# A change to a kernel

A Trainium2 kernel in Tile. Each change is traced through the code before it is run; then its result is given, and at the end why.

## The inputs

From the reference program:

~~~python
D_MODEL = 2048
BATCH = 1
SEQ = 256
DEPTH = 2
CHUNK = 64
N_GROUPS = 4
W_G = D_MODEL // N_GROUPS
D_MIX = N_GROUPS * W_G
GMLP_BLOCK = 128
GMLP_HEADS = 4
GMLP_HEAD_DIM = W_G // GMLP_HEADS
MLA_NOPE = 128
MLA_ROPE = 64
MLA_V = 128
MLA_HEADS = W_G // MLA_V
Q_LORA = 3 * D_MODEL // 16
KV_LORA = D_MODEL // 8
ROPE_THETA = 10000.0
Q_BLOCK = 128
SCONV_K = 3
CONF_K = 31
D_FF = 11 * D_MODEL // 4
FFN_K = 3
LN_EPS = 1e-5
RMS_EPS = 1e-6
ALPHA = (2.0 * DEPTH) ** 0.25
BETA = (8.0 * DEPTH) ** -0.25
IN_WIDTHS = (2 * W_G, Q_LORA, KV_LORA, MLA_ROPE, W_G, W_G, W_G, 2 * W_G)
IN_COLS = sum(IN_WIDTHS)
IN_SPLITS = tuple(sum(IN_WIDTHS[:i + 1]) for i in range(len(IN_WIDTHS) - 1))
kernel_name = "hybrid_headgroup_streaming_encoder"
_drawn_inputs = setup_inputs
def setup_inputs(seed: int = 0) -> dict:
    key = jax.random.key(seed)
    ks = jax.random.split(key, 32)
    L = DEPTH
    def nrm(k, shape, scale):
        return jax.random.normal(k, shape, jnp.float32) * scale
    return {
        "x": nrm(ks[0], (BATCH, SEQ, D_MODEL), 1.0),
        "c": nrm(ks[1], (BATCH, D_MODEL), 1.0),
        "w_mod": nrm(ks[2], (L, D_MODEL, 6 * D_MODEL), 0.5 * D_MODEL ** -0.5),
        "b_mod": nrm(ks[3], (L, 6 * D_MODEL), 0.01),
        "w_in": nrm(ks[4], (L, D_MODEL, IN_COLS), D_MODEL ** -0.5),
        "gmlp_ln_g": 1.0 + nrm(ks[5], (L, W_G), 0.02),
        "gmlp_ln_b": nrm(ks[6], (L, W_G), 0.02),
        "gmlp_w_s": nrm(ks[7], (L, GMLP_HEADS, GMLP_BLOCK, GMLP_BLOCK), GMLP_BLOCK ** -0.5),
        "gmlp_b_s": nrm(ks[8], (L, GMLP_HEADS, GMLP_BLOCK), 0.02),
        "mla_q_norm": 1.0 + nrm(ks[9], (L, Q_LORA), 0.02),
        "mla_w_uq": nrm(ks[10], (L, Q_LORA, MLA_HEADS * (MLA_NOPE + MLA_ROPE)), Q_LORA ** -0.5),
        "mla_kv_norm": 1.0 + nrm(ks[11], (L, KV_LORA), 0.02),
        "mla_w_ukv": nrm(ks[12], (L, KV_LORA, MLA_HEADS * (MLA_NOPE + MLA_V)), KV_LORA ** -0.5),
        "sconv_w": nrm(ks[13], (L, SCONV_K, W_G), SCONV_K ** -0.5),
        "conf_w_dw": nrm(ks[14], (L, CONF_K, W_G), CONF_K ** -0.5),
        "conf_b_dw": nrm(ks[15], (L, W_G), 0.02),
        "conf_ln_g": 1.0 + nrm(ks[16], (L, W_G), 0.02),
        "conf_ln_b": nrm(ks[17], (L, W_G), 0.02),
        "w_out": nrm(ks[18], (L, D_MIX, D_MODEL), BETA * D_MIX ** -0.5),
        "post_mix_g": 1.0 + nrm(ks[19], (L, D_MODEL), 0.02),
        "post_mix_b": nrm(ks[20], (L, D_MODEL), 0.02),
        "ffn_w_up": nrm(ks[21], (L, D_MODEL, 2 * D_FF), D_MODEL ** -0.5),
        "ffn_w_conv": nrm(ks[22], (L, FFN_K, D_FF), FFN_K ** -0.5),
        "ffn_b_conv": nrm(ks[23], (L, D_FF), 0.02),
        "ffn_w_down": nrm(ks[24], (L, D_FF, D_MODEL), BETA * D_FF ** -0.5),
        "post_ffn_g": 1.0 + nrm(ks[25], (L, D_MODEL), 0.02),
        "post_ffn_b": nrm(ks[26], (L, D_MODEL), 0.02),
    }
def setup_inputs(seed=0):
    import zlib
    import numpy as np
    out = dict(_drawn_inputs(seed))
    spreads = {}
    factors = {'b_mod': 4.303,
     'gmlp_ln_g': 8.0,
     'gmlp_ln_b': 8.0,
     'gmlp_b_s': 8.0,
     'mla_q_norm': 8.0,
     'mla_kv_norm': 8.0,
     'conf_b_dw': 8.0,
     'conf_ln_g': 8.0,
     'conf_ln_b': 8.0,
     'ffn_b_conv': 7.922}
    for name, (base, spread) in spreads.items():
        noise = np.random.default_rng([zlib.crc32(name.encode()), seed]).standard_normal(out[name].shape)
        drawn = base * np.exp(spread * noise) if base else spread * noise
        out[name] = __import__('jax').numpy.asarray(drawn.astype(out[name].dtype))
    for name, factor in factors.items():
        out[name] = (out[name] * factor).astype(out[name].dtype)
    return out
~~~

## The kernel

This version passes the check below. Parts that the changes do not touch are left out, as marked.

~~~python
from contextlib import ExitStack
import concourse.bass as bass
import concourse.tile as tile
from concourse import mybir
from concourse._compat import with_exitstack
F32 = mybir.dt.float32
F32R = mybir.dt.float32r
AF = mybir.ActivationFunctionType
ALU = mybir.AluOpType
AX = mybir.AxisListType
P = 128
D = 2048
S = 256
DEPTH = 2
W_G = 512
KT = D // P
D_FF = 5632
NF = D_FF // P
Q_LORA = 384
KV_LORA = 256
HEADS = 4
IN_COLS = 4288
C_UV, C_Q, C_SB, C_SC, C_AG = 0, 1024, 1728, 2240, 3264
ALPHA = (2.0 * DEPTH) ** 0.25
LN_EPS = 1e-5
RMS_EPS = 1e-6
ATT_SCALE = 192.0 ** -0.5
# ... lines 28 to 39 stand in the diff
MODS_AHEAD = 3
BATCHES = ((0, 4), (4, 4), (8, 4), (12, 4))
FEED_US, BLOCK_US, LEAD_US = 2.7, 0.432, 6.0
UQ_ORDER = [h * 192 + c for h in range(4) for c in range(128)] + [h * 192 + 128 + c for h in range(4) for c in range(64)]
PARAMS = 16 + 2 * (96 + 153 + 176)
class Packed:
    def __init__(self, nc, name, size):
        self.flat = nc.dram_tensor(f"in_{name}_dram", (size,), F32, kind="ExternalInput").ap()
        self.size, self.at, self.plan = size, 0, []
    def take(self, width, cut):
        at = self.at
        self.at += P * width
        assert self.at <= self.size
        self.plan.append((at, width, cut))
        return self.flat[at : at + P * width].rearrange("(p c) -> p c", p=P)
    def array(self, a):
        import numpy as np
        assert self.at == self.size == a.size
        flat = np.empty(self.size, np.float32)
        for at, width, cut in self.plan:
            flat[at : at + P * width] = cut(a).reshape(-1)
        return flat
def rows_of(l, k0, nk, c0, width):
    return lambda a: a[l, k0 * P : (k0 + nk) * P, c0 : c0 + width].reshape(nk, P, width).transpose(1, 0, 2)
@with_exitstack
def encoder_kernel(ctx: ExitStack, tc: tile.TileContext, A: dict, consts: bass.AP, out: bass.AP):
    nc = tc.nc
    pe, act, dve, pool = nc.tensor, nc.scalar, nc.vector, nc.gpsimd
    keep = ctx.enter_context(tc.tile_pool(name="keep", bufs=1))
    rawp = ctx.enter_context(tc.tile_pool(name="rawp", bufs=4))
    splitp = ctx.enter_context(tc.tile_pool(name="splitp", bufs=4))
    tmpp = ctx.enter_context(tc.tile_pool(name="tmpp", bufs=4))
    actp = ctx.enter_context(tc.tile_pool(name="actp", bufs=10))
    slotp = ctx.enter_context(tc.tile_pool(name="slotp", bufs=11))
    smallp = ctx.enter_context(tc.tile_pool(name="smallp", bufs=2))
    accp = ctx.enter_context(tc.tile_pool(name="accp", bufs=6, space=bass.MemoryType.PSUM))
    gatep = ctx.enter_context(tc.tile_pool(name="gatep", bufs=2))
# ... lines 77 to 88 left out
    def ident_act(o, i, scale, bias):
        return act.activation(out=o, in_=i, func=AF.Identity, scale=scale, bias=bias)
    def slot(name, dtype=F32):
        return slotp.tile([P, 1024], dtype, tag="slot", name=name)
    cst = keep.tile([P, 1024], F32, name="cst")
# ... lines 94 to 122 left out
        ps = acc_tile("ps_c")
        mm(ps, ones[0:1, :], crow[0:1, i * 512 : (i + 1) * 512], True, True)
        act.activation(out=crep[:, i * 512 : (i + 1) * 512], in_=ps, func=AF.Silu)
    at = [16 + l * 425 for l in range(DEPTH)]
    bcol = [par[:, at[l] : at[l] + 96] for l in range(DEPTH)]
    PM = [par[:, at[l] + 96 : at[l] + 249] for l in range(DEPTH)]
    PF = [par[:, at[l] + 249 : at[l] + 425] for l in range(DEPTH)]
    def plus_one(l, *ms):
        for m in ms:
            b = bcol[l][:, m * KT : (m + 1) * KT]
            dve.tensor_scalar(out=b, in0=b, scalar1=1.0, scalar2=None, op0=ALU.add)
    plus_one(0, SCALE_M)
    def rest_of_constants():
        nc.sync.dma_start(out=par[:, 112:PARAMS], in_=A["params"][:, 112:PARAMS])
        nc.sync.dma_start(out=cst[:, 128:1024], in_=consts[:, 128:1024])
        plus_one(0, SCALE_F, GATE_M, GATE_F)
        plus_one(1, SCALE_M, SCALE_F, GATE_M, GATE_F)
# ... lines 140 to 142 left out
    order_dep = mybir.DependencyInfo(mybir.DependencyClass.NoSync, mybir.DependencyReason.DATA)
    def mod_block(l, m, kt, col):
        raw = raw_tile("wmod")
        c0 = m * D + kt * P
        nc.sync.dma_start(out=raw, in_=A["w_mod"].take(D, lambda a: a[l, :, c0 : c0 + P].T))
        i = dve.scalar_tensor_tensor(
            out=raw, in0=raw, scalar=1.0, in1=crep, op0=ALU.mult, op1=ALU.mult, accum_out=col
# ... lines 150 to 154 left out
    GATES = [(l, m) for l in range(DEPTH) for m in (GATE_M, GATE_F)]
    chores = []
    def chore():
        if chores and chores[0]():
            chores.pop(0)
# ... lines 160 to 166 left out
    def column_steps(l, m, k0=0, k1=KT):
        if k0 == 0:
            columns[(l, m)] = [keep.tile([P, KT], F32, name=f"{n}_{l}_{m}") for n in ("sums", "mod")]
        sums, cols = columns[(l, m)]
        for kt in range(k0, k1):
            last_step[0] = mod_block(l, m, kt, sums[:, kt : kt + 1]).ins.name
            if kt == k1 - 1:
                dve.tensor_tensor(
                    out=cols[:, k0:k1], in0=sums[:, k0:k1], in1=bcol[l][:, m * KT + k0 : m * KT + k1], op=ALU.add
                )
                for j in range(k0, k1):
                    MOD[(l, m, j)] = cols[:, j : j + 1]
                if m in (GATE_M, GATE_F) and k1 == KT:
                    chores.extend(gate_rows(l, m, cols))
                if (l, m) == (0, SHIFT_F) and k1 == KT:
# ... lines 182 to 188 stand in the diff
        late["row"] = gatep.tile([P, D], F32, tag="gate", name="late_row")[:, : (KT - LATE) * P]
        pool.dma_start(out=late["row"], in_=line.rearrange("p k -> (p k)").partition_broadcast(P))
# ... lines 191 to 197 stand in the diff
                part = raw[:, h * n : (h + 1) * n]
                dve.scalar_tensor_tensor(
                    out=part, in0=part, scalar=1.0, in1=late["row"], op0=ALU.mult, op1=ALU.mult,
# ... lines 201 to 213 stand in the diff
            rows = keep.tile([KT, P], F32, tag="rows", name=f"rows_{l}_{m}")
            act.copy(rows, ps[0:KT, 0:P])
            nc.scalar.dma_start(out=line, in_=rows)
            return True
        def spread():
            if GATES.index((l, m)) > len(closed) + 1:
                return False
            g = gatep.tile([P, D], F32, tag="gate", name=f"gate_{l}_{m}")
            nc.sync.dma_start(out=g, in_=line.rearrange("k c -> (k c)").partition_broadcast(P))
            GATE[(l, m)] = g
            return True
# ... lines 225 to 231 stand in the diff
    def phase(l, name):
        pace["phase"] = name
        pace["rate"] = RATES[l][name]
    def pump():
        pace["credit"] += pace["rate"]
        while pace["credit"] >= 1.0:
            pace["credit"] -= 1.0
            next(mods, None)
    def need(l, m):
        rows = m in (GATE_M, GATE_F)
        last = LATE - 1 if (l, m) == (0, SHIFT_F) else KT - 1
        while (l, m) not in GATE if rows else (l, m, last) not in MOD:
            if rows and (l, m, KT - 1) in MOD:
                before = len(chores)
                chore()
                assert len(chores) < before
            else:
                assert next(mods, "end") != "end"
    pending = []
    postponed = []
    background = []
    def flush():
        while pending:
            pending.pop(0)()
    def drain_background():
        while background:
            background.pop(0)()
    def stream(load, products, bg=0):
        item = load()
        flush()
        pending.append(lambda: products(item))
# ... lines 263 to 268 stand in the diff
        if n > 0:
            hold[kind][1] = n - 1
            tc.add_manual_dep(i.ins, name, order_dep, reason="the norm is what the next products wait for")
    exact_turn = [0]
    def weights(w, k0, nk, c0, width, exact=False, spare=0):
        w, l = w
        n = nk * width
        if exact:
            parts, per = [], min(nk, max(1, 1024 // width))
            for k in range(0, nk, per):
                if spare:
                    r = slot("wexact")
# ... lines 281 to 285 left out
                nc.sync.dma_start(out=r[:, :m], in_=w.take(m, rows_of(l, k0 + k, per, c0, width)))
                for j in range(per):
                    parts.append((r[:, j * width : (j + 1) * width], None))
            return parts
        raw = raw_tile("wraw")
        nc.sync.dma_start(out=raw[:, :n], in_=w.take(n, rows_of(l, k0, nk, c0, width)))
        per = max(1, 1024 // width)
        parts = []
        for k in range(0, nk, per):
            m = per * width
            if k < spare:
                hi, lo = slot("thi", F32R), slot("tlo", F32R)
            else:
                hi = splitp.tile([P, 1024], F32R, tag="whi", name="whi")
                lo = splitp.tile([P, 1024], F32R, tag="wlo", name="wlo")
            r = raw[:, k * width : k * width + m]
            held(act.copy(hi[:, :m], r), "cast")
            i = dve.tensor_tensor(out=lo[:, :m], in0=r, in1=hi[:, :m].bitcast(F32), op=ALU.subtract)
            held(i, "split")
            for j in range(per):
                parts.append((hi[:, j * width : (j + 1) * width], lo[:, j * width : (j + 1) * width]))
        return parts
    def act_pair(name):
        both = actp.tile([P, 4 * S], F32R, tag="act", name=name).rearrange("p (k h t) -> p k h t", k=2, h=2)
        return [both[:, :, 0, :], both[:, :, 1, :], both]
# ... lines 311 to 319 stand in the diff
        box = {}
        def products(item, u):
            if u == 0:
                box["c"] = [acc_tile(f"{name}_c{i}") for i in range((ncm + 1) // 2)]
                box["t"] = [[acc_tile(f"{name}_t{t}{i}") for i in range(ntm)] for t in range(2)]
                box["h"] = list(hT)
            for part in (range(0, min(4, ncm)), range(4, ncm)):
                for k, (hi, lo) in enumerate(item):
                    kt = u * nk + k
                    st, sp = kt == 0, kt == KT - 1
                    for i in part:
                        o = box["c"][i // 2][:, (i % 2) * S : (i % 2 + 1) * S]
                        off = slice(i * P, (i + 1) * P)
                        first = st and i % 2 == 0
                        if lo is None:
                            mm(o, hi[:, off], hF(kt), first, sp)
                        else:
                            xh, xl = (h[:, kt % 2, :] for h in box["h"][kt // 2][:2])
                            mm(o, hi[:, off], xh, first, False)
                            mm(o, hi[:, off], xl, False, False)
                            mm(o, lo[:, off], xh, False, sp)
            for k, (hi, lo) in enumerate(item):
                kt = u * nk + k
                st, sp = kt == 0, kt == KT - 1
                for i in range(ntm):
                    off = slice(ncm * P + i * 512, ncm * P + (i + 1) * 512)
                    for t in range(2):
                        tok = slice(t * P, (t + 1) * P)
                        o = box["t"][t][i]
                        if lo is None:
                            mm(o, hF(kt)[:, tok], hi[:, off], st, sp)
                        else:
                            xh, xl = (h[:, kt % 2, tok] for h in box["h"][kt // 2][:2])
                            mm(o, xh, hi[:, off], st, False)
                            mm(o, xh, lo[:, off], False, False)
                            mm(o, xl, hi[:, off], False, sp)
        def load(u, spare=spare):
            return weights(w, u * nk, nk, c0, width, hF is not None, spare if u == 0 else 0)
        def end():
            then(box["c"], box["t"])
        return KT // nk, load, products, end, bg
    def group2(w, c0, name, then, bg=0, spare=0, apart=False):
        nk = 4
        box = {}
        def products(item, u):
            if u == 0:
                box["c"] = [acc_tile(f"{name}_c{i}") for i in range(4)]
                box["h"] = list(hT)
            if apart:
                for part in (range(0, 2), range(2, 4)) if u == 0 else (range(0, 4),):
                    for low in (0, 1):
                        for k, w_k in enumerate(item):
                            kt = u * nk + k
                            both = box["h"][kt // 2][2][:, kt % 2, :, :]
                            for i in part:
                                o, a = box["c"][i], w_k[low][:, i * P : (i + 1) * P]
                                if low:
                                    mm(o[:, :S], a, both[:, 0, :], False, kt == KT - 1)
                                else:
                                    mm(o, a, both.rearrange("p h t -> p (h t)"), kt == 0, False)
                return
            for part in (range(0, 2), range(2, 4)):
                for k, (hi, lo) in enumerate(item):
                    kt = u * nk + k
                    both = box["h"][kt // 2][2][:, kt % 2, :, :]
                    for i in part:
                        o = box["c"][i]
                        off = slice(i * P, (i + 1) * P)
                        mm(o, hi[:, off], both.rearrange("p h t -> p (h t)"), kt == 0, False)
                        mm(o[:, :S], lo[:, off], both[:, 0, :], False, kt == KT - 1)
        def load(u):
            return weights(w, u * nk, nk, c0, 512, False, spare if u == 0 else 0)
        return KT // nk, load, products, lambda: then(box["c"]), bg
    def latent_group(w, c0, name, then, hF=None, bg=0):
        nk = 2
        box = {}
        def products(item, u):
            if u == 0:
                box["wide"] = [acc_tile(f"{name}_w{t}")[:, 0:Q_LORA] for t in range(2)]
                box["narrow"] = [acc_tile(f"{name}_n{t}")[:, 0 : 704 - Q_LORA] for t in range(2)]
                box["h"] = list(hT)
            for k, (hi, lo) in enumerate(item):
                kt = u * nk + k
                st, sp = kt == 0, kt == KT - 1
                for t in range(2):
                    tok = slice(t * P, (t + 1) * P)
                    outs = ((box["wide"][t], slice(0, Q_LORA)), (box["narrow"][t], slice(Q_LORA, 704)))
                    if lo is None:
                        for o, c in outs:
                            mm(o, hF(kt)[:, tok], hi[:, c], st, sp)
                        continue
                    xh, xl = (h[:, kt % 2, tok] for h in box["h"][kt // 2][:2])
                    for o, c in outs:
                        mm(o, xh, hi[:, c], st, False)
                    for o, c in outs:
                        mm(o, xh, lo[:, c], False, False)
                    for o, c in outs:
                        mm(o, xl, hi[:, c], False, sp)
        def load(u):
            return weights(w, u * nk, nk, c0, 704, hF is not None)
        return KT // nk, load, products, lambda: then(box["wide"], box["narrow"]), bg
    hN, first = [], []
    def first_group(w, c0, then):
        parts = []
        for u in range(KT // 4):
            parts.extend(p for p, _ in weights(w, 4 * u, 4, c0, 512, True, int(u < 3)))
        def products(t):
            ps = acc_tile(f"first{t}")
            made = []
            for kt in range(KT):
                i = pe.matmul(
                    ps, hN[kt // 4][:, kt % 4, t * P : (t + 1) * P], parts[kt],
                    start=kt == 0, stop=kt == KT - 1, skip_group_check=True,
                )
                made.append(i.ins.name)
            pending.append(lambda: then(t, ps))
            return made
        first.append(products)
        flush()
        for u in range(KT // 4):
            pump()
    def run(g, ahead=0):
        units, load, products, end, bg = g
        loaded = []
        def get(u):
            while len(loaded) < min(u + 1 + (ahead if u > 0 else 0), units):
# ... lines 446 to 452 stand in the diff
    last_norm, last_power = [None, None], [None]
    def rstd_of(stats, name, want_nmr):
        mv = smallp.tile([P, 2], F32, tag="mv", name=f"mv_{name}", bufs=4)
        dve.bn_aggr(out=mv, in_=stats)
        r = smallp.tile([P, 2], F32, tag="rs", name=f"rs_{name}", bufs=4)
        dve.tensor_scalar(out=r[:, 0:1], in0=mv[:, 1:2], scalar1=LN_EPS, scalar2=None, op0=ALU.add)
        last_power[0] = power(r[:, 0:1], r[:, 0:1])
        if want_nmr:
            last_norm[0] = dve.scalar_tensor_tensor(
                out=r[:, 1:2], in0=mv[:, 0:1], scalar=-1.0, in1=r[:, 0:1], op0=ALU.mult, op1=ALU.mult
# ... lines 463 to 467 left out
    def to_hN(t, q, r, l, m_shift, m_scale, after=None):
        xn = tmp_tile("xn")
        i = ident_act(xn, X[t][:, q * 512 : (q + 1) * 512], r[:, 0:1], r[:, 1:2])
        if t == 0 and q >= 2:
            tc.add_manual_dep(i.ins, turned[q - 2], order_dep, reason="the first blocks' products come first")
        ps = ms_tile("ps_xT")
        for j in range(4):
            i = pe.transpose(ps[:, j * P : (j + 1) * P], xn[:, j * P : (j + 1) * P], ident)
            if after is not None:
                tc.add_manual_dep(i.ins, after, order_dep, reason="the other tile's products come first")
        for j in range(4):
            src, dst = ps[:, j * P : (j + 1) * P], hN[q][:, j, t * P : (t + 1) * P]
            sc = MOD[(l, m_scale, 4 * q + j)]
            without = (l, m_shift) == (0, SHIFT_F) and 4 * q + j >= LATE
            sh = None if without else MOD[(l, m_shift, 4 * q + j)]
            if t == 0 or j % 2 == 0:
                if without:
                    last_norm[1] = act.activation(out=dst, in_=src, func=AF.Copy, scale=sc)
                else:
                    last_norm[1] = ident_act(dst, src, sc, sh)
                turned[q] = last_norm[1].ins.name
            elif without:
                last_norm[0] = dve.tensor_scalar(out=dst, in0=src, scalar1=sc, scalar2=None, op0=ALU.mult)
            else:
                last_norm[0] = dve.tensor_scalar(
                    out=dst, in0=src, scalar1=sc, scalar2=sh, op0=ALU.mult, op1=ALU.add
                )
    CHUNKS = ((0, 1024), (1024, 512), (1536, 512))
    def out_proj(l, stage, w, src, order, gate_of, name, post_g, post_b, before, then, plain=0, bg=0):
# ... lines 497 to 499 left out
        def products(t, item, ps, u, nk):
            parts, acts = item
            for k, (hi, lo) in enumerate(parts):
                st = u == 0 and k == 0
                sp = (u + 1) * nk == nkt and k == nk - 1
                n = len(ps[t])
                cols = [slice(i * 512, (i + 1) * 512) for i in range(n)]
                ahi, alo = acts[k]
                ah = ahi[:, t * P : (t + 1) * P]
                if lo is None:
                    for i in range(n):
                        mm(ps[t][i], ah, hi[:, cols[i]], st, sp)
                    continue
                for i in range(n):
                    mm(ps[t][i], ah, hi[:, cols[i]], st, False)
                for i in range(n):
                    mm(ps[t][i], ah, lo[:, cols[i]], False, False)
                al = alo[:, t * P : (t + 1) * P]
                for i in range(n):
                    mm(ps[t][i], al, hi[:, cols[i]], False, sp)
# ... lines 520 to 547 left out
        def norm(t):
            gb = box["gb"]
            mv, r = rstd_of(stats[t], f"{name}p{t}", False)
            if then is not None:
                junk = acc_tile("junk")
                sums = smallp.tile([P, 16], F32, tag="sums", name=f"sums_{name}{t}")
# ... lines 554 to 601 left out
        for c0, width in CHUNKS:
# ... lines 603 to 606 left out
            def load(u, c0=c0, width=width, nk=nk, units=units, last=last):
                item = load_unit(u, c0, width, nk, units, last)
# ... lines 609 to 669 left out
    def mixers(l, w_in, Y, hF=None, first_mod=None, quarter=None):
# ... lines 671 to 713 left out
        def conv_d(glu):
            yd = slot("convD").rearrange("p (j s) -> p j s", j=4)
            def tap(j, k):
                if k == 30:
                    ident_act(yd[:, j, :], glu[:, j, :], CW(30, j), CB(j))
                else:
# ... lines 720 to 727 left out
                    if scales:
                        tc.add_manual_dep(i.ins, scales.pop(), data_dep, reason="the power's operands share a port with this")
            scaled = []
            def taps(k):
# ... lines 732 to 735 left out
                if len(scaled) < 4:
                    scaled.append(actp.tile([P, 1024], F32, tag="act", name="scaled").rearrange("p (j s) -> p j s", j=4))
                t, n = scaled[(29 - k) % 4], S - 30 + k
                for j in range(4):
                    i = act.activation(out=t[:, j, :n], in_=glu[:, j, :n], func=AF.Copy, scale=CW(k, j))
                    if attended:
                        tc.add_manual_dep(i.ins, attended[0], order_dep, reason="the latents come first")
# ... lines 743 to 757 left out
        def norm_d(yd):
            box = {}
            def mean():
                Y["d"] = slot("yd").rearrange("p (j s) -> p j s", j=4)
# ... lines 762 to 764 left out
            def centred():
                for j in range(4):
                    dve.scalar_tensor_tensor(
                        out=yd[:, j, :], in0=box["mean"][:, :S], scalar=-1.0 / W_G, in1=yd[:, j, :],
                        op0=ALU.mult, op1=ALU.add,
# ... lines 770 to 781 left out
            def deviation():
                rd = smallp.tile([P, 4], F32, tag="rd", name="rd")
                dve.tensor_scalar(
                    out=rd[:, 0:2], in0=box["var"][:, 0:2], scalar1=1.0 / W_G, scalar2=LN_EPS, op0=ALU.mult, op1=ALU.add
# ... lines 786 to 788 left out
                for t in range(2):
                    dve.tensor_scalar(
                        out=dg[:, t * P : (t + 1) * P], in0=ident, scalar1=rd[:, 2 + t : 3 + t], scalar2=None, op0=ALU.mult
# ... lines 792 to 796 left out
            def scaled():
                for j in range(4):
                    dve.tensor_tensor(out=yd[:, j, :], in0=yd[:, j, :], in1=box["r"][:, :S], op=ALU.mult)
                for j in range(4):
                    act.activation(out=Y["d"][:, j, :], in_=yd[:, j, :], func=AF.Silu, scale=CG(j), bias=CLB(j))
            return [mean, centred, variance, deviation, spread, scaled]
        def mix_u(cps, _):
            Y["a"] = slot("ya").rearrange("p (j s) -> p j s", j=4)
            for b in range(2):
                act.activation(
                    out=Y["a"][:, 2 * b : 2 * b + 2, :],
                    in_=cps[b].rearrange("p (j s) -> p j s", j=2),
                    func=AF.Gelu_apprx_tanh,
                )
        def joined_u(cps):
            Y["a"] = slot("ya").rearrange("p (j s) -> p j s", j=4)
            for b, t in joined(cps):
                act.activation(out=Y["a"][:, 2 * b : 2 * b + 2, :], in_=t, func=AF.Gelu_apprx_tanh)
# ... lines 815 to 821 stand in the diff
            nc.sync.dma_start(out=ga, in_=A["gmlp"][l])
            wT = ga[:, 0:512].rearrange("p (h i) -> p h i", h=4)
            pool.memset(wT[64:128, :, 0:64], 0.0)
            for t in range(2):
                st = smallp.tile([P, 1, 6], F32, tag="stA", name="stA")
                dve.bn_stats(out=st[:, 0, :], in_=va[:, t, :])
                mv, r = rstd_of(st, f"A{t}", False)
                dve.scalar_tensor_tensor(
                    out=va[:, t, :], in0=va[:, t, :], scalar=mv[:, 0:1], in1=ga[:, 512:1024], op0=ALU.subtract, op1=ALU.mult
                )
                dve.scalar_tensor_tensor(
                    out=va[:, t, :], in0=va[:, t, :], scalar=r[:, 0:1], in1=ga[:, 1024:1536], op0=ALU.mult, op1=ALU.add
                )
            for b in range(2):
# ... lines 836 to 843 left out
                for t in range(2):
                    dve.tensor_tensor(
# ... lines 846 to 848 left out
                        op=ALU.add,
                    )
                dve.tensor_tensor(
# ... lines 852 to 854 left out
                    op=ALU.mult,
                )
        def mix_b(wide, narrow):
            if hF is None:
                wq0, wq1, wkv = raw_tile("wq0"), raw_tile("wq1"), raw_tile("wkv")
                WQ = [wq0[:, 0:768], wq0[:, 768:1536], wq1[:, 0:768]]
                WKV = [wkv[:, 0:1024], wkv[:, 1024:2048]]
            else:
                WQ = [actp.tile([P, 1024], F32, tag="act", name=f"wq{j}")[:, 0:768] for j in range(3)]
                WKV = [actp.tile([P, 1024], F32, tag="act", name=f"wkv{j}") for j in range(2)]
# ... lines 865 to 871 left out
            if hF is not None:
                for _ in range(MODS_AHEAD):
                    next(mods, None)
                stepped.append(last_step[0])
# ... lines 876 to 901 left out
        def attend(WQ, WKV, lat, q01, rr):
            qg = slot("qg")[:, :768].rearrange("p (j s) -> p j s", j=3)
            kvr = slot("kvr")[:, :768].rearrange("p (j s) -> p j s", j=3)
            def behind(i):
                if stepped:
                    tc.add_manual_dep(i.ins, stepped[0], order_dep, reason="these steps' weights land before the latents turn")
# ... lines 908 to 1123 left out
    def by_blocks(l, w_in, hF, first_mod, quarter, mix_d, mix_u, gelu_v, mix_v, mix_b, mix_c, mix_e):
# ... lines 1125 to 1129 left out
        at = {"mods": 0, "dma": 10.0, "dve": 15.0, "pe": 0.0}
# ... lines 1131 to 1154 left out
        def keep_part(g, ps):
            if len(parts[g]) < len(BATCHES) - 1:
                both = actp.tile([P, 1024], F32, tag="act", name=f"part{g}")
                for i in range(2):
                    act.copy(both[:, i * 512 : (i + 1) * 512], ps[i])
                parts[g].append(both)
            else:
                parts[g].append(ps)
        def total(g):
            *sums, ps = parts[g]
            for other in sums[1:]:
                dve.tensor_tensor(out=sums[0], in0=sums[0], in1=other, op=ALU.add)
            halves = [sums[0][:, i * 512 : (i + 1) * 512] for i in range(2)]
            for i in range(2):
                dve.tensor_tensor(out=halves[i], in0=ps[i], in1=halves[i], op=ALU.add)
# ... lines 1170 to 1172 left out
        for k0, nkt in BATCHES:
            accV = [ms_tile(f"V{l}_{t}") for t in range(2)]
# ... lines 1175 to 1184 left out
            keep_part("V", accV)
            if k0 + nkt == KT:
                mix_d(accD, None)
                mix_u(accU, None)
                for t, v in enumerate(total("V")):
                    gelu_v(t, v)
            es = []
            for kt in range(k0, k0 + nkt, 2):
                es.extend(load(kt, 2, C_SB, 512))
            accE = [ms_tile(f"E{l}_{i}") for i in range(2)]
            for kt, w in enumerate(es, k0):
                channels(accE, kt, w, kt == k0, kt == k0 + nkt - 1)
            keep_part("E", accE)
        sumE = total("E")
        postponed.append(mix_v)
        phase(l, "B")
        run(latent_group(w_in, C_Q, f"B{l}", mix_b, hF=hf, bg=STEPS[l]["B"]))
        phase(l, "C")
        def mix_ce(cps, tps):
            mix_c(cps, tps)
            mix_e(sumE, None)
        run(group(w_in, C_SC, 1024, f"C{l}", mix_ce, hF=hf, bg=STEPS[l]["C"]), 2)
    def ffn_up(l, G):
        pf = PF[l]
        w = (A["ffn_w_up"], l)
# ... lines 1210 to 1216 stand in the diff
                    t = tmp_tile("second").rearrange("p (j s) -> p j s", j=2)
                    for i in range(2):
                        act.copy(t[:, i, :], cps[2 * b + i][:, S:])
                        out.append(t[:, i, :])
                return out
            def gated(cps, j0=j0):
                G.append(slot("g").rearrange("p (j s) -> p j s", j=4))
                for i, t in enumerate(second(cps)):
                    dve.tensor_tensor(out=G[j0 // 4][:, i, :], in0=cps[i][:, :S], in1=t, op=ALU.add)
                conv(j0)
            def conv(j0):
                if l == 0 and j0 < 8:
                    late["then"].append([lambda j=j0 + i: gate_late(j) for i in range(4)])
                else:
# ... lines 1231 to 1237 stand in the diff
                    G.append(slot("g").rearrange("p (j s) -> p j s", j=4))
                rows = tmp_tile("gt")
                act.copy(rows, ps)
                pt = ms_tile("ps_gT")
                for j in range(4):
                    pe.transpose(pt[:, j * P : (j + 1) * P], rows[:, j * P : (j + 1) * P], ident)
                dve.tensor_copy(G[0][:, :, t * P : (t + 1) * P], pt.rearrange("p (j s) -> p j s", j=4))
                if t == 1:
                    conv(0)
            def gate_conv(j):
                x = G[j // 4][:, j % 4, :]
                u = tmp_tile("u")[:, :S]
                ident_act(u, x, col(2, j), col(3, j))
                for k, sh in ((1, 1), (0, 2)):
                    dve.scalar_tensor_tensor(
# ... lines 1253 to 1274 stand in the diff
                    dve.tensor_tensor(out=t, in0=cps[i][:, :S], in1=t, op=ALU.add)
                    g = G[j0 // 4][:, i, :]
                    dve.tensor_tensor(out=g, in0=g, in1=t, op=ALU.mult)
# ... lines 1278 to 1286 stand in the diff
            products(item, u)
            for kt in range(max(LATE, 4 * u), 4 * u + 4):
                h, col = hN[kt // 4][:, kt % 4, :], MOD[(0, SHIFT_F, kt)]
                hi, lo = (x[:, kt % 2, :] for x in hT[kt // 2][:2])
                ident_act(hi, h, 1.0, col)
                dve.scalar_tensor_tensor(
                    out=lo, in0=h, scalar=col, in1=hi.bitcast(F32), op0=ALU.add, op1=ALU.subtract
                )
        return units, load, then, end, bg
    def normed_T(hF):
        mvs, rs = [], []
        for t in range(2):
# ... lines 1299 to 1302 left out
            mvs.append(mv)
            rs.append(r)
        powers = last_power[0].ins.name
        spare = acc_tile("spare")
        def warm(i, n):
            for _ in range(n):
                j = pe.matmul(spare[:, :P], ident, ident, start=True, stop=True, skip_group_check=True)
                tc.add_manual_dep(j.ins, i.ins.name, order_dep, reason="the transposes come first")
        def quarter(q, after):
            for t, (mv, r) in enumerate(zip(mvs, rs)):
# ... lines 1313 to 1316 left out
                i = ident_act(xn, X[t][:, q * 512 : (q + 1) * 512], r[:, 0:1], r[:, 1:2])
                if after is not None:
                    tc.add_manual_dep(i.ins, after, order_dep, reason="the first block's products come first")
# ... lines 1320 to 1324 left out
                dst = hF[q][:, :, t * P : (t + 1) * P]
                act.copy(dst, ps.rearrange("p (j t) -> p j t", j=4))
        return quarter, powers
    def first_mod_of(hF, powers):
        sums = {}
        def block(kt, m):
            if m == SHIFT_M:
                sums[kt] = keep.tile([P, 2], F32, name=f"sums_0_{kt}")
            i = mod_block(0, m, kt, sums[kt][:, m : m + 1])
            if m == SHIFT_M:
                if kt == 0:
                    tc.add_manual_dep(i.ins, powers, data_dep, reason="the power's operands share a port with this")
                return
            both = keep.tile([P, 2], F32, name=f"mod_0_{kt}")
            bias = bcol[0].rearrange("p (m k) -> p m k", m=6)[:, 0:2, kt]
            dve.tensor_tensor(out=both, in0=sums[kt], in1=bias, op=ALU.add)
            sh, sc = both[:, 0:1], both[:, 1:2]
            h = hF[kt // 4][:, kt % 4, :]
            return ident_act(h, h, sc, sh).ins.name
# ... lines 1344 to 1349 left out
    def modulated(l, m_shift, m_scale):
        made = []
        def then(t, r):
# ... lines 1353 to 1370 left out
    for l in range(DEPTH):
        Y = {}
        if l == 0:
            hF = [slot(f"hF{q}").rearrange("p (j s) -> p j s", j=4) for q in range(4)]
            quarter, powers = normed_T(hF)
            mixers(l, (A["w_in"], l), Y, hF, first_mod_of(hF, powers), quarter)
        else:
            mixers(l, (A["w_in"], l), Y)
        phase(l, "out")
        out_proj(
# ... lines 1381 to 1383 left out
            lambda i, Y=Y: Y["abcd"[i]],
# ... lines 1385 to 1392 left out
            bg=STEPS[l]["out"],
        )
        G = []
        ffn_up(l, G)
        phase(l, "down")
        out_proj(
            l,
            "down",
            (A["ffn_w_down"], l),
            lambda i, G=G: G[i],
            list(range(NF)),
            gate(l, GATE_F),
# ... lines 1405 to 1407 left out
            needs(l + 1, SHIFT_M, SCALE_M) if l + 1 < DEPTH else None,
            modulated(l + 1, SHIFT_M, SCALE_M) if l + 1 < DEPTH else None,
# ... lines 1410 to 1413 left out
def _params(v):
    import numpy as np
    cols = lambda a: a.reshape(-1, P).T
    parts = [cols(v["c"])]
    for l in range(DEPTH):
# ... lines 1419 to 1421 left out
        ):
            parts.append(cols(v[name][l]))
    return np.ascontiguousarray(np.concatenate(parts, axis=1))
def _gmlp(v):
    import numpy as np
    w = np.transpose(v["gmlp_w_s"], (0, 3, 1, 2)).reshape(DEPTH, P, W_G)
    rows = [v["gmlp_ln_g"], v["gmlp_ln_b"], v["gmlp_b_s"].reshape(DEPTH, W_G)]
    rows = [np.broadcast_to(r[:, None, :], (DEPTH, P, W_G)) for r in rows]
    return np.ascontiguousarray(np.concatenate([w] + rows, axis=2))
# ... lines 1431 to 1439 stand in the diff
    rot64 = np.zeros((64, 64), np.float32)
    for r in range(32):
        rot64[r + 32, r] = -1.0
        rot64[r, r + 32] = 1.0
    rot = np.zeros((128, 128), np.float32)
    rot[:64, :64] = rot64
    rot[64:, 64:] = rot64
    c = np.zeros((128, 1024), np.float32)
# ... lines 1448 to 1453 left out
    inv = (10000.0 ** (-np.arange(0, 64, 2, dtype=np.float64) / 64.0)).astype(np.float32)
    ang = (np.arange(256, dtype=np.float32)[None, :] * inv[:, None]).astype(np.float32)
    c[:, 512:768] = np.tile(np.cos(ang.astype(np.float64)), (4, 1)).astype(np.float32)
    c[:, 768:1024] = np.tile(np.sin(ang.astype(np.float64)), (4, 1)).astype(np.float32)
    return c
def build(inputs):
    import numpy as np
    import concourse.bacc as bacc
    nc = bacc.Bacc("TRN2", target_bir_lowering=False, num_devices=1)
    v = {name: np.asarray(a, dtype=np.float32) for name, a in inputs.items()}
    arrays, A = {}, {}
    direct = {name: v[name] for name in _PLAIN}
    direct.update(params=_params(v), gmlp=_gmlp(v), consts=_constants(), late=_late(v))
    for name, a in direct.items():
        a = np.ascontiguousarray(a)
# ... lines 1469 to 1473 left out
    out = nc.dram_tensor("out_0_dram", (1, S, D), F32, kind="ExternalOutput").ap()
# ... lines 1475 to 1484 left out
~~~

## The check

Each version is built for the chip and then run in the instruction-level simulator with its race detector on. The run must end, and the outputs must be finite and agree with the reference within bounds. A version can fail by a data race, a semaphore race, a deadlock, NaN or inf, wrong values, a read of memory that it has not written, or a refusal by the build. The simulator fills memory that was never written with NaN and refuses most reads of bytes that still belong to an earlier tile. Tile gives a tile its slot at its first write; tiles of one tag take their slots in the order in which the code first writes them, while other ready work may be reordered; a deadlock over slots is found when the kernel is built.

## Change 1, to the kernel above

~~~diff
--- before.py
+++ after.py
@@ -28,12 +28,12 @@
 NEG = -1e30
 SHIFT_M, SCALE_M, GATE_M, SHIFT_F, SCALE_F, GATE_F = range(6)
 RATES = [
-    dict(B=1.3, attend=1.3, C=1.9, out=1.0, out_next=0.0, out_last=0.0, up_first=1.0, up=0.75, down=0.7, down_next=0.7, down_last=0.0),
-    dict(D=1.0, U=0.0, V=0.0, B=0.0, C=0.0, E=0.9, attend=0.0, out=0.6, out_next=0.6, out_last=0.0, up_first=0.3, up=0.3, down=0.7, down_next=0.7, down_last=0.0),
+    dict(B=1.3, attend=1.3, C=1.9, out=1.0, out_next=0.0, out_last=0.0, up_first=0.5, up_late=0.75, up_renewed=0.25, up=0.75, down=0.7, down_next=0.7, down_last=0.0),
+    dict(D=1.0, U=0.0, V=0.0, B=0.0, C=0.0, E=0.9, attend=0.0, out=0.6, out_next=0.6, out_last=0.0, up_first=0.3, up_late=0.3, up_renewed=0.3, up=0.3, down=0.7, down_next=0.7, down_last=0.0),
 ]
 STEPS = [
     dict(B=1, C=6, out=2, up=2),
-    dict(U=7, B=4, C=4, E=8, out=0, up=2),
+    dict(U=6, B=(1, 4, 5, 5, 5, 5, 5, 5), C=4, E=8, out=0, up=2),
 ]
 PLAIN_UNITS = 2
 LATE = 8
@@ -182,7 +182,7 @@
                     chores.append(lambda: late_row(cols[:, LATE:KT]))
             yield
             chore()
-    late = {"sums": keep.tile([P, 12], F32, name="late"), "then": []}
+    late = {"sums": keep.tile([P, 16], F32, name="late"), "then": [], "tasks": []}
     def late_row(cols):
         line = dramp.tile([P, KT - LATE], F32, name="line_late")
         pool.dma_start(out=line, in_=cols)
@@ -191,7 +191,7 @@
         return True
     def late_steps():
         n = (KT - LATE) * P
-        for i in range(6):
+        for i in range(8):
             raw = raw_tile("wlate")
             nc.sync.dma_start(out=raw, in_=A["late"][i])
             for h in range(2):
@@ -201,13 +201,13 @@
                     accum_out=late["sums"][:, 2 * i + h : 2 * i + h + 1],
                 )
             if i % 2 == 1:
-                background.extend(late["then"].pop(0))
+                late["tasks"].extend(late["then"].pop(0))
             yield
             chore()
     def gate_rows(l, m, cols):
         line = dramp.tile([KT, P], F32, name=f"line_{l}_{m}")
         def turn():
-            if pace["phase"] in ("up_first", "up"):
+            if pace["phase"].startswith("up"):
                 return False
             ps = ms_tile("ps_gate")
             pe.transpose(ps[0:KT, 0:P], cols, ident)
@@ -225,7 +225,7 @@
         return [turn, spread]
     mods = mod_stream(
         [(0, GATE_M), (0, SCALE_F), (0, SHIFT_F, 0, LATE), (0, SHIFT_F, LATE, KT)]
-        + [(0, GATE_F, 0, 4), late_steps, (0, GATE_F, 4, KT), (1, SHIFT_M), (1, SCALE_M)]
+        + [(0, GATE_F, 0, 3), late_steps, (0, GATE_F, 3, KT), (1, SHIFT_M), (1, SCALE_M)]
         + [(1, GATE_M), (1, SHIFT_F), (1, SCALE_F), (1, GATE_F)]
     )
     pace = {"rate": 0.0, "credit": 0.0, "phase": None}
@@ -263,6 +263,8 @@
         pump()
         for _ in range(min(bg, len(background))):
             background.pop(0)()
+        if late["tasks"]:
+            late["tasks"].pop(0)()
     hold = {"cast": [None, 0], "split": [None, 0], "mod": [None, 0]}
     def held(i, kind):
         name, n = hold[kind]
@@ -311,9 +313,10 @@
     hT = []
     def new_hT():
         hT[:] = [act_pair("hT") for _ in range(KT // 2)]
+    last_cast = [None]
     def split(dst, src):
         hi, lo = dst[:2]
-        act.copy(hi, src)
+        last_cast[0] = act.copy(hi, src).ins.name
         dve.tensor_tensor(out=lo, in0=src, in1=hi.bitcast(F32), op=ALU.subtract)
     def group(w, c0, width, name, then, ntm=0, nk=2, hF=None, bg=0, spare=0):
         ncm = (width - 512 * ntm) // P
@@ -446,7 +449,8 @@
                 loaded.append(load(len(loaded)))
             return loaded[u]
         for u in range(units):
-            stream(lambda: get(u), lambda item, u=u: products(item, u), bg)
+            n = bg[u] if isinstance(bg, tuple) else bg
+            stream(lambda: get(u), lambda item, u=u: products(item, u), n)
             pending.extend(postponed)
             postponed.clear()
         pending.append(end)
@@ -815,7 +819,9 @@
         def gelu_v(t, ps):
             if t == 0:
                 Y["v"] = slot("va").rearrange("p (t c) -> p t c", t=2)
-            act.activation(out=Y["v"][:, t, :], in_=ps, func=AF.Gelu_apprx_tanh)
+            i = act.activation(out=Y["v"][:, t, :], in_=ps, func=AF.Gelu_apprx_tanh)
+            if hF is None:
+                tc.add_manual_dep(i.ins, last_cast[0], order_dep, reason="the norm is what the next products wait for")
         def mix_v():
             ua, va = Y["a"], Y["v"]
             ga = raw_tile("gmlp")
@@ -1210,7 +1216,7 @@
         col = lambda k, j: pf[:, k * NF + j : k * NF + j + 1]
         for c0 in range(0, D_FF, 512):
             gi, j0 = c0 // 512, c0 // P
-            phase(l, "up_first" if gi == 0 else "up")
+            phase(l, "up_first" if gi == 0 else "up_late" if gi == 1 else "up")
             def second(cps):
                 out = []
                 for b in range(2):
@@ -1231,7 +1237,8 @@
                     background.extend([lambda j=j0 + i: gate_conv(j) for i in range(4)])
             def gate_late(j):
                 x = G[j // 4][:, j % 4, :]
-                ident_act(x, x, 1.0, late["sums"][:, j : j + 1])
+                at = j + j // 4 * 4
+                ident_act(x, x, 1.0, late["sums"][:, at : at + 1])
                 gate_conv(j)
             def gated_first(t, ps):
                 if t == 0:
@@ -1253,22 +1260,17 @@
                         out=u[:, sh:], in0=x[:, : S - sh], scalar=col(k, j), in1=u[:, sh:], op0=ALU.mult, op1=ALU.add
                     )
                 act.activation(out=x, in_=u, func=AF.Silu)
-            def value_late(i):
-                v0, v1 = late["values"]
-                for j in (2 * i, 2 * i + 1):
-                    g = G[0][:, j, :]
-                    dve.scalar_tensor_tensor(
-                        out=g, in0=v0[:, j, :], scalar=late["sums"][:, 8 + j : 9 + j], in1=g, op0=ALU.add, op1=ALU.mult
-                    )
-                g = G[1][:, 2 * i : 2 * i + 2, :]
-                dve.tensor_tensor(out=g, in0=g, in1=v1[:, 2 * i : 2 * i + 2, :], op=ALU.mult)
-            def valued_late(cps):
-                v = actp.tile([P, 1024], F32, tag="act", name="value").rearrange("p (j s) -> p j s", j=4)
-                late.setdefault("values", []).append(v)
+            def valued_late(cps, gi=gi):
+                v = slot("value").rearrange("p (j s) -> p j s", j=4)
                 for i, t in enumerate(second(cps)):
                     dve.tensor_tensor(out=v[:, i, :], in0=cps[i][:, :S], in1=t, op=ALU.add)
-                if len(late["values"]) == 2:
-                    late["then"].append([lambda i=i: value_late(i) for i in range(2)])
+                def value(j):
+                    g = G[gi][:, j, :]
+                    dve.scalar_tensor_tensor(
+                        out=g, in0=v[:, j, :], scalar=late["sums"][:, 8 * gi + 4 + j : 8 * gi + 5 + j], in1=g,
+                        op0=ALU.add, op1=ALU.mult,
+                    )
+                late["then"].append([lambda j=j: (value(j), value(j + 1)) for j in (0, 2)])
             def valued(cps, j0=j0):
                 drain_background()
                 for i, t in enumerate(second(cps)):
@@ -1278,9 +1280,12 @@
             if gi == 0:
                 first_group(w, c0, gated_first)
             else:
-                g = group2(w, c0, f"g{l}{gi}", gated, bg=STEPS[l]["up"] if l == 0 and gi == 2 else 0)
-                run(renewing(g) if l == 0 and gi == 1 else g)
-            run(group2(w, D_FF + c0, f"v{l}{gi}", valued_late if l == 0 and gi < 2 else valued, bg=STEPS[l]["up"]))
+                run(group2(w, c0, f"g{l}{gi}", gated))
+            if gi < 2:
+                phase(l, "up_renewed" if gi == 1 else "up_late")
+            v = group2(w, D_FF + c0, f"v{l}{gi}", valued_late if l == 0 and gi < 2 else valued, bg=STEPS[l]["up"])
+            run(renewing(v) if l == 0 and gi == 1 else v)
+        assert not late["tasks"] and not late["then"]
     def renewing(g):
         units, load, products, end, bg = g
         def then(item, u):
@@ -1431,9 +1436,9 @@
 def _late(v):
     import numpy as np
     w = v["ffn_w_up"][0, LATE * P :].reshape(KT - LATE, P, 2 * D_FF)
-    groups = [w[:, :, c : c + 512] for c in (0, 512, D_FF)]
-    w = np.concatenate(groups, axis=2).reshape(KT - LATE, P, 6, 2, P)
-    return np.ascontiguousarray(w.transpose(2, 4, 3, 1, 0).reshape(6, P, 2 * P * (KT - LATE)))
+    groups = [w[:, :, c : c + 512] for c in (0, D_FF, 512, D_FF + 512)]
+    w = np.concatenate(groups, axis=2).reshape(KT - LATE, P, 8, 2, P)
+    return np.ascontiguousarray(w.transpose(2, 4, 3, 1, 0).reshape(8, P, 2 * P * (KT - LATE)))
 def _constants():
     import numpy as np
     eye = np.eye(128, dtype=np.float32)
~~~

### Trace

1. Inventory, in diff order.
   - `RATES`: `up_first` is now 0.5, with new keys `up_late` and `up_renewed` in both layers.
   - `STEPS[1]`: `U=6`, and `B` becomes an 8-tuple.
   - `late`: `sums` goes from 12 to 16 columns, and there is a new list `tasks`.
   - `late_steps`: 8 trips instead of 6, and `then` is popped into `tasks`.
   - `turn`: `startswith("up")`.
   - `mods`: GATE_F is split at 3 instead of 4.
   - `stream`: pops one late task per unit.
   - `split`: records `last_cast`.
   - `run`: indexes a tuple `bg`.
   - `gelu_v`: an order edge in layer 1.
   - `ffn_up`: new phases, a new index in `gate_late`, `valued_late` in tag "slot" instead of "act", and renewal moved from gate group 1 to value group 1. A final assert is added.
   - `_late`: four column groups, 8 blocks.

2. Data layout of `late`. `groups` is now (0, D_FF, 512, D_FF + 512): gate 0, value 0, gate 1, value 1. The concatenation is (8, 128, 2048), reshaped to (8, 128, 8, 2, 128). Transpose (2,4,3,1,0) gives (8, 128, 2, 128, 8), and a row is 2·128·8 = 2048 elements. Trip i, half h reads `raw[:, h*n : (h+1)*n]` with n = 1024, in (p k) order, which is the order of `line.rearrange("p k -> (p k)")`. Column 2i+h then belongs to channel block 2i+h. The last trip writes columns 14 and 15 of 16. This agrees.

3. Column indices. `at = j + j // 4 * 4` gives j=0..3 → 0..3 and j=4..7 → 8..11, which are gate 0 and gate 1. `8 * gi + 4 + j` gives 4..7 for gi=0 and 12..15 for gi=1, which are value 0 and value 1. Both match step 2.

4. Does value group 1 now really lack the late shift? Renewal is `run(renewing(v))` for gi == 1. Inside, `products(item, u)` comes first, then kt in `range(max(LATE, 4 * u), 4 * u + 4)` is rewritten. Unit u of `group2` touches only kt = 4u..4u+3, so every product of value 1 uses unshifted hT, as does gate 1 before it. All four groups need the correction and all four get it. Group 2 and later read renewed hT. `lo` is h + col − hi from hN, so one shift is added once.

5. Are the MOD columns there when renewal is traced? `MOD[(0, SHIFT_F, kt)]` for 8..15 is set only at kt == 15, the eighth step after the first half, and `need` guarantees the first half. Pumps: first group 4·0.5 = 2, value 0 4·0.75 = 3, gate 1 another 3, so 8 steps before value 1 starts. Renewal for u=2 is flushed inside the stream of u=3, after three more pumps of 0.25, for a total of 8.75. Eight steps are complete and starting credit is never negative. The margin is slim but exact, and these fractions are exact in floating point.

6. Is `late["row"]` made before `late_steps`? `late_row` is appended in step 8; the resume of step 9 runs `chore()`. GATE_F 0..3 takes steps 9, 10 and 11, and the first late trip is step 12. The GATE_M chores were forced by the out projection's need for that gate, so `late_row` is at the head. Shortening the lead from four steps to three still leaves three chances.

7. Can `late["then"].pop(0)` meet an empty list? Pops fall at steps 13, 15, 17 and 19. Pushes: gate 0 at the first group's end, value 0 at gate 1's first flush (5 steps done), gate 1 at value 1's first flush (8), value 1 at group 2's first flush (9). If s0 steps were done early, the last needs 9 + s0 < 19. The older code popped its third entry at step 18, pushed after 14 + s0, so s0 is at most 3. No empty pop.

8. Are tasks finished, and in order? With s0 = 0, counting pumps from gi = 2 at 0.75, pops occur at pumps 6, 8, 11 and 14. `stream` runs one task after each pump: four gate 0 tasks at 6..9, two value 0 at 10 and 11, gate 1 at 12..15, value 1 at 16 and 17. The list is FIFO, so `gate_late` with its conv and Silu precedes `value(j)` on the same G tile. The assert stands outside the loop, after 72 such pumps, so both lists are empty. In layer 1 neither is filled.

9. Closures. `value` uses the `v` of its own call and the default `gi`; `lambda j=j: (value(j), value(j + 1))` for 0 and 2 covers four columns. The operation is (v + sum)·g with all operands in SBUF from partition 0 and a [P,1] pointer scalar, legal on VectorE.

10. Slots of tag "slot", 11 of them. Where hN is allocated is left out; take the worst case, four of these slots. First group: 4 hN + 6 "wexact" + G0 = 11, as before. After its products the six are free: G0, value 0, G1, value 1 and hN make 8. hN's last read is the renewal in value 1, before G2. G3 is written at pump 13 and G4 at 21; value 0 is released by the task at 11 and value 1 by that at 17. The peak afterwards is G0..G3 plus value 1, well below 11. G10, the eleventh G, comes long after. No release waits for a later tile of the tag that these slots cannot hold. Tag "act" loses two users.

11. Does `late["row"]` held longer block a gate row? Tag "gate" has two buffers. `turn` for (0, GATE_F) returns False throughout every "up" phase, including the new names, so its spread follows all late trips. `None.startswith` would raise, but the first `turn` needs 16 GATE_M steps, and those come after `phase(l, "B")` in the printed lines.

12. `gelu_v` edge. `last_cast[0]` names an already traced ScalarE copy; layer 0's hT casts already give it a name before layer 1. The edge is NoSync from a later instruction to an earlier one on the same engine. VA and the PSUM tile are not inputs of that cast, whose output sits in tag "act". No cycle through printed lines. Data dependencies of the Gelu stay tracked by Tile.

13. `B` tuple: `latent_group` has KT // 2 = 8 units and the tuple has 8 entries, summing to 36. With four U units, U + B was 28 + 32 = 60 and is 24 + 36 = 60. The call in layer 1 is left out; a direct use with `min(bg, ...)` would fail, but `run` converts it before `stream`. Layer 0 keeps an integer.

14. Weighing. The likeliest break was a lookup or pop too early at trace time; the counts 8 of 8 and 9 + s0 below 19 close both. The riskiest new access is renewal reading `MOD[(0, SHIFT_F, kt)]` in value group 1, closed by `up_first=0.5, up_late=0.75` giving eight steps first. Residual risk lies in left-out layer 1 lines around the background work. The forecast is a pass.

Verdict before the run: it passes the check (chance of passing: 85 in 100).

### Result

The version passed the check.

## Why change 1 passed

A near version read memory that it had not written, or went out of bounds:

~~~text
RuntimeError: Attempt to read data for sbuf tensor late_118 (id: 15) accessed memory that's uninitialized
~~~

From that version to this one:

~~~diff
--- before.py
+++ after.py
@@ -1238,5 +1238,6 @@
             def gate_late(j):
                 x = G[j // 4][:, j % 4, :]
-                ident_act(x, x, 1.0, late["sums"][:, j : j + 1])
+                at = j + j // 4 * 4
+                ident_act(x, x, 1.0, late["sums"][:, at : at + 1])
                 gate_conv(j)
             def gated_first(t, ps):
@@ -1267,5 +1268,5 @@
                     g = G[gi][:, j, :]
                     dve.scalar_tensor_tensor(
-                        out=g, in0=v[:, j, :], scalar=late["sums"][:, 8 + 4 * gi + j : 9 + 4 * gi + j], in1=g,
+                        out=g, in0=v[:, j, :], scalar=late["sums"][:, 8 * gi + 4 + j : 8 * gi + 5 + j], in1=g,
                         op0=ALU.add, op1=ALU.mult,
                     )
@@ -1436,5 +1437,5 @@
     import numpy as np
     w = v["ffn_w_up"][0, LATE * P :].reshape(KT - LATE, P, 2 * D_FF)
-    groups = [w[:, :, c : c + 1024] for c in (0, D_FF)]
+    groups = [w[:, :, c : c + 512] for c in (0, D_FF, 512, D_FF + 512)]
     w = np.concatenate(groups, axis=2).reshape(KT - LATE, P, 8, 2, P)
     return np.ascontiguousarray(w.transpose(2, 4, 3, 1, 0).reshape(8, P, 2 * P * (KT - LATE)))
~~~

The tightest point is which columns of `late["sums"]` exist when each task list is released. Trip i of `late_steps` writes columns 2i and 2i+1, and `if i % 2 == 1` pops one entry of `late["then"]`. The four pops therefore follow the writes of columns 0..3, 4..7, 8..11 and 12..15. The entries are pushed in program order: gate 0, value 0, gate 1, value 1.

`groups = [... for c in (0, D_FF, 512, D_FF + 512)]` puts the sums in that same order. `at = j + j // 4 * 4` (0..3, 8..11) and `8 * gi + 4 + j` (4..7, 12..15) read them there. Each task reads only columns already written.

The near version laid out gate 0, gate 1, value 0, value 1. Its second pop released value 0 with columns 0..7 written, while `8 + 4 * gi + j` named 8..11. The writers of 8..11 are the next two trips, while value 0's two tasks wait in `late["tasks"]` behind gate 0's four. Which comes first hangs on the steps and credit at the start of `ffn_up`, which left-out lines settle. With the trace's s0 = 0 each write would just precede its read, at pumps 10 and 11. One step further on, columns 10 and 11 are read at pump 9 and written at pump 10. Tile can only order a read behind writes already traced, and the message "accessed memory that's uninitialized" on `late_118` shows that a read came first. The message names the tensor only, but value 0's is the one entry whose columns are not all written at its pop. The rule comes from the code's order and the message.

On a chip. No chip run of this version is shown, and a pass in the simulator leaves that open.

The trace in hindsight. The forecast was right. Steps 2, 3, 7 and 8 decide it together: they give the column order and the pop order. No step compares the columns written at each pop with those its task reads, which is the near version's fault.

Step 13 is false: "summing to 36" should be 1+4+6·5 = 35, so U + B goes from 60 to 59, not "24 + 36 = 60". Step 6 is false: "still leaves three chances"; `chore()` after the yields of steps 8, 9, 10 and 11 makes four.

Recounts hold for 8 and 8.75 steps, pushes 5, 8, 9, pops 13 to 19, pumps 6, 8, 11, 14, and 72 pumps. Steps 6, 10, 11 and 13 rested partly on left-out lines; the pass settles their doubts for the checker.

To carry over. When deferred tasks are released in stages while a shared tile fills, list for each release the columns written so far and the columns its task reads; agreement between the data layout and the index formulas alone does not show the order.
